# A change to a kernel

A Trainium2 kernel in Tile for eight cores. Each change is traced through the code before it is run; then its result is given, and at the end why.

## The reference

~~~python
import jax, jax.numpy as jnp
from jax import lax
import numpy as np
D_MODEL = 1024
BATCH = 1
SEQ = 1024
DEPTH = 1
GRID_W = 64
CTX_LEN = 256
N_Q_HEADS = 8
N_KV_HEADS = 2
HEAD_DIM = 64
GROUP = N_Q_HEADS // N_KV_HEADS
ATTN_DIM = N_Q_HEADS * HEAD_DIM
KV_DIM = N_KV_HEADS * HEAD_DIM
CONV_DIM = D_MODEL - ATTN_DIM
MIX_DIM = ATTN_DIM + CONV_DIM
CONV_K = 3
OFF_K = ATTN_DIM
OFF_V = OFF_K + KV_DIM
OFF_B = OFF_V + KV_DIM
OFF_C = OFF_B + CONV_DIM
OFF_U = OFF_C + CONV_DIM
MIX_IN_DIM = OFF_U + CONV_DIM
D_FF = 2816
N_MOD = 9
ROPE_THETA = 10000.0
Q_BLOCK = 128
ATTN_SCALE = HEAD_DIM ** -0.5
EPS = 1e-6
kernel_name = "hybrid_dit_attn_shortconv_macaron"
def rmsnorm(x, g):
    x32 = x.astype(jnp.float32)
    y = x32 * lax.rsqrt(jnp.mean(x32 * x32, axis=-1, keepdims=True) + EPS)
    return (y * g.astype(jnp.float32)).astype(x.dtype)
def modulate(h, shift, scale):
    return h * (1 + scale) + shift
def swiglu(h, w_in, w_out):
    gate, up = jnp.split(h @ w_in, 2, axis=-1)
    return (jax.nn.silu(gate) * up) @ w_out
def axial_rope_tables(n_tokens):
    rows = n_tokens // GRID_W
    row = jnp.repeat(jnp.arange(rows, dtype=jnp.float32), GRID_W)
    col = jnp.tile(jnp.arange(GRID_W, dtype=jnp.float32), rows)
    n_freq = HEAD_DIM // 4
    inv = ROPE_THETA ** (-jnp.arange(n_freq, dtype=jnp.float32) / n_freq)
    ang = jnp.concatenate([row[:, None] * inv, col[:, None] * inv], axis=-1)
    return jnp.cos(ang)[:, None, :], jnp.sin(ang)[:, None, :]
def apply_rope(x, cos, sin):
    xr = x.astype(jnp.float32).reshape(x.shape[:-1] + (HEAD_DIM // 2, 2))
    x0, x1 = xr[..., 0], xr[..., 1]
    out = jnp.stack([x0 * cos - x1 * sin, x0 * sin + x1 * cos], axis=-1)
    return out.reshape(x.shape).astype(x.dtype)
def gqa_softmax(q, k, v):
    s = jnp.einsum('bqkgd,bskd->bkgqs', q, k, preferred_element_type=jnp.float32) * ATTN_SCALE
    p = jax.nn.softmax(s, axis=-1).astype(v.dtype)
    return jnp.einsum('bkgqs,bskd->bqkgd', p, v)
def latent_attention(q, k, v, kc, vc):
    b, s = q.shape[:2]
    nb = s // Q_BLOCK
    k_all = jnp.concatenate([kc, k], axis=1)
    v_all = jnp.concatenate([vc, v], axis=1)
    qb = q.reshape(b, nb, Q_BLOCK, N_KV_HEADS, GROUP, HEAD_DIM).transpose(1, 0, 2, 3, 4, 5)
    o = lax.map(lambda qi: gqa_softmax(qi, k_all, v_all), qb)
    return o.transpose(1, 0, 2, 3, 4, 5).reshape(b, s, ATTN_DIM)
def context_attention(q, kc, vc):
    b, l = q.shape[:2]
    o = gqa_softmax(q.reshape(b, l, N_KV_HEADS, GROUP, HEAD_DIM), kc, vc)
    return o.reshape(b, l, ATTN_DIM)
def short_conv3(u, w):
    up = jnp.pad(u, ((0, 0), (1, 1), (0, 0)))
    return up[:, :-2] * w[0] + up[:, 1:-1] * w[1] + up[:, 2:] * w[2]
def split_heads(p, q_norm, k_norm):
    b, l = p.shape[:2]
    q = rmsnorm(p[..., :OFF_K].reshape(b, l, N_Q_HEADS, HEAD_DIM), q_norm)
    k = rmsnorm(p[..., OFF_K:OFF_V].reshape(b, l, N_KV_HEADS, HEAD_DIM), k_norm)
    v = p[..., OFF_V:OFF_B].reshape(b, l, N_KV_HEADS, HEAD_DIM)
    gb, gc, u = p[..., OFF_B:OFF_C], p[..., OFF_C:OFF_U], p[..., OFF_U:]
    return q, k, v, gb, gc, u
def setup_float32(seed: int = 0) -> dict:
    key = jax.random.key(0)
    ks = jax.random.split(key, 24)
    f32 = jnp.float32
    nrm = lambda k, shape, s: jax.random.normal(k, shape, f32) * s
    gain = lambda k, shape: 1.0 + 0.05 * jax.random.normal(k, shape, f32)
    return {
        "x": nrm(ks[0], (BATCH, SEQ, D_MODEL), 1.0),
        "c": nrm(ks[1], (BATCH, D_MODEL), 1.0),
        "ctx": nrm(ks[2], (BATCH, CTX_LEN, D_MODEL), 1.0),
        "c_ctx": nrm(ks[3], (D_MODEL,), 1.0),
        "w_ada": nrm(ks[4], (DEPTH, D_MODEL, N_MOD * D_MODEL), 0.5 * D_MODEL ** -0.5),
        "b_ada": nrm(ks[5], (DEPTH, N_MOD * D_MODEL), 0.02),
        "norm_ffn1": gain(ks[6], (DEPTH, D_MODEL)),
        "w_ffn1_in": nrm(ks[7], (DEPTH, D_MODEL, 2 * D_FF), D_MODEL ** -0.5),
        "w_ffn1_out": nrm(ks[8], (DEPTH, D_FF, D_MODEL), D_FF ** -0.5),
        "norm_mix": gain(ks[9], (DEPTH, D_MODEL)),
        "w_mix_in": nrm(ks[10], (DEPTH, D_MODEL, MIX_IN_DIM), D_MODEL ** -0.5),
        "q_norm": gain(ks[11], (DEPTH, HEAD_DIM)),
        "k_norm": gain(ks[12], (DEPTH, HEAD_DIM)),
        "conv_w": nrm(ks[13], (DEPTH, CONV_K, CONV_DIM), CONV_K ** -0.5),
        "attn_out_norm": gain(ks[14], (DEPTH, ATTN_DIM)),
        "conv_out_norm": gain(ks[15], (DEPTH, CONV_DIM)),
        "w_mix_out": nrm(ks[16], (DEPTH, MIX_DIM, D_MODEL), MIX_DIM ** -0.5),
        "norm_ffn2": gain(ks[17], (DEPTH, D_MODEL)),
        "w_ffn2_in": nrm(ks[18], (DEPTH, D_MODEL, 2 * D_FF), D_MODEL ** -0.5),
        "w_ffn2_out": nrm(ks[19], (DEPTH, D_FF, D_MODEL), D_FF ** -0.5),
        "final_norm": gain(ks[20], (D_MODEL,)),
    }
def reference_float32(x, c, ctx, c_ctx, w_ada, b_ada, norm_ffn1, w_ffn1_in, w_ffn1_out,
              norm_mix, w_mix_in, q_norm, k_norm, conv_w, attn_out_norm, conv_out_norm,
              w_mix_out, norm_ffn2, w_ffn2_in, w_ffn2_out, final_norm):
    b, s, d = x.shape
    cos, sin = axial_rope_tables(s)
    for l in range(DEPTH):
        update_ctx = l < DEPTH - 1
        m = (jax.nn.silu(c) @ w_ada[l] + b_ada[l]).reshape(b, 1, N_MOD, d)
        mc = (jax.nn.silu(c_ctx) @ w_ada[l] + b_ada[l]).reshape(1, 1, N_MOD, d)
        x = x + 0.5 * m[:, :, 2] * swiglu(modulate(rmsnorm(x, norm_ffn1[l]), m[:, :, 0], m[:, :, 1]),
                                          w_ffn1_in[l], w_ffn1_out[l])
        ctx = ctx + 0.5 * mc[:, :, 2] * swiglu(modulate(rmsnorm(ctx, norm_ffn1[l]), mc[:, :, 0], mc[:, :, 1]),
                                               w_ffn1_in[l], w_ffn1_out[l])
        px = modulate(rmsnorm(x, norm_mix[l]), m[:, :, 3], m[:, :, 4]) @ w_mix_in[l]
        pc = modulate(rmsnorm(ctx, norm_mix[l]), mc[:, :, 3], mc[:, :, 4]) @ w_mix_in[l]
        q, k, v, gb, gc, u = split_heads(px, q_norm[l], k_norm[l])
        qc, kc, vc, gbc, gcc, uc = split_heads(pc, q_norm[l], k_norm[l])
        a = latent_attention(apply_rope(q, cos, sin), apply_rope(k, cos, sin), v, kc, vc)
        sc = gb * short_conv3(gc * u, conv_w[l])
        mix = jnp.concatenate([rmsnorm(a, attn_out_norm[l]), rmsnorm(sc, conv_out_norm[l])], axis=-1)
        x = x + m[:, :, 5] * (mix @ w_mix_out[l])
        if update_ctx:
            ac = context_attention(qc, kc, vc)
            scc = gbc * short_conv3(gcc * uc, conv_w[l])
            mixc = jnp.concatenate([rmsnorm(ac, attn_out_norm[l]), rmsnorm(scc, conv_out_norm[l])], axis=-1)
            ctx = ctx + mc[:, :, 5] * (mixc @ w_mix_out[l])
            ctx = ctx + 0.5 * mc[:, :, 8] * swiglu(modulate(rmsnorm(ctx, norm_ffn2[l]), mc[:, :, 6], mc[:, :, 7]),
                                                   w_ffn2_in[l], w_ffn2_out[l])
        x = x + 0.5 * m[:, :, 8] * swiglu(modulate(rmsnorm(x, norm_ffn2[l]), m[:, :, 6], m[:, :, 7]),
                                          w_ffn2_in[l], w_ffn2_out[l])
    return rmsnorm(x, final_norm)
_drawn_inputs = setup_float32
def setup_float32(seed=0):
    import zlib
    import numpy as np
    out = dict(_drawn_inputs(seed))
    spreads = {}
    factors = {'ctx': 3.343,
     'norm_ffn1': 7.09,
     'norm_mix': 3.115,
     'q_norm': 8.0,
     'k_norm': 8.0,
     'attn_out_norm': 26.546,
     'conv_out_norm': 24.854,
     'norm_ffn2': 7.902}
    for name, (base, spread) in spreads.items():
        noise = np.random.default_rng([zlib.crc32(name.encode()), seed]).standard_normal(out[name].shape)
        drawn = base * np.exp(spread * noise) if base else spread * noise
        out[name] = __import__('jax').numpy.asarray(drawn.astype(out[name].dtype))
    for name, factor in factors.items():
        out[name] = (out[name] * factor).astype(out[name].dtype)
    return out
def setup_inputs():
    return {k: jnp.asarray(v).astype(jnp.bfloat16) for k, v in setup_float32(0).items()}
def reference(**inputs):
    out = reference_float32(**{k: v.astype(jnp.float32) for k, v in inputs.items()})
    return jax.tree.map(lambda v: v.astype(jnp.bfloat16), out)
~~~

## The kernel

This version passes the check below. Parts that the changes do not touch are left out, as marked.

~~~python
import numpy as np
import ml_dtypes
from concourse import mybir, bass
from concourse.libnrt import (
    PhysicalAddress,
    get_dma_mask_from_physical,
    logical_to_physical_core_id,
)
BF = mybir.dt.bfloat16
F16 = mybir.dt.float16
F32 = mybir.dt.float32
AF = mybir.ActivationFunctionType
ALU = mybir.AluOpType
AX = mybir.AxisListType.X
POOL = mybir.EngineType.Pool
EPS = 1e-6
IB = [(0, 2), (2, 5), (5, 8), (8, 11)]
SEND_AFTER = {3: (0, 4), 7: (4, 8), 9: (8, 10), 10: (10, 11)}
def input_shard_spec():
    return {"x": (None, ("core_a", "core_b"), None), "ctx": (None, ("core_a", "core_b"), None)}
def _tables():
    eye = np.eye(128, dtype=np.float32)
# ... lines 23 to 41 left out
def kernel(tc, ins, outs):
    nc = tc.nc
    V, S, P, T = nc.vector, nc.scalar, nc.gpsimd, nc.tensor
    G = [list(range(8))]
# ... lines 46 to 55 left out
    ORDERED = {mybir.EngineType.PE, mybir.EngineType.Activation, mybir.EngineType.DVE}
    def arms(n, peer):
        for arm in tc.SwitchCoreId([POOL], n=n):
            lg = arm.logical
            rank = lg % 8
            dst = peer(rank)
            if n == 128:
                pd = arm.pa.phys ^ 1
            else:
                pd = logical_to_physical_core_id(
                    (lg % 128) - rank + dst, arm.node_id_4, trn_type="TRN2"
                )
            pa = PhysicalAddress.from_phys(pd)
            mask = get_dma_mask_from_physical(arm.pa.phys % 128, pd)
            yield rank, arm.pa.rid, pa.pnc, mask
# ... lines 71 to 74 left out
    ):
        def ps(dt=F32, tag="ps"):
            return pp.tile([128, 512 if dt == F32 else 1024], dt, name=tag, tag=tag, bufs=6 if tag == "ps" else 2)
        bulks = []
        def load(out, in_, depth=3):
            d = nc.sync.dma_start(out=out, in_=in_)
            if len(bulks) >= depth:
                tc.add_manual_dep(
                    d.ins, bulks[-depth].ins.name,
                    mybir.DependencyInfo(mybir.DependencyClass.Sync, mybir.DependencyReason.DATA),
                    reason="pace",
                )
            bulks.append(d)
            return d
        adaA = cp.tile([128, 8, 4], F32, name="adaA")
        adaB = cp.tile([128, 8, 14], F32, name="adaB")
        recv1 = cp.tile([128, 11, 160], F16, name="recv1")
        KAB = cp.tile([128, 2, 8, 160], F16, name="KAB")
        KA, KB = KAB[:, 0], KAB[:, 1]
        vall = cp.tile([128, 8, 160], F16, name="vall")
        edges = cp.tile([128, 10, 8], F16, name="edges")
        h2r = recv1[:].rearrange("p a c -> p (a c)")[:, 0:1024].rearrange("p (t c) -> p t c", t=8)
        recv2 = KAB[:].rearrange("p a r c -> p (a r c)")[:, 0:1408].rearrange("p (t c) -> p t c", t=11)
        warm = cp.tile([128, 512], F16, name="warm", tag="gu")
# ... lines 99 to 104 left out
        ct = cp.tile([16, 128], BF, name="ct")
        nc.sync.dma_start(out=ct[0:8], in_=ins["c"].rearrange("o (t p) -> (o t) p", p=128))
        nc.sync.dma_start(out=ct[8:16], in_=ins["c_ctx"].rearrange("(t p) -> t p", p=128))
        cbf = cp.tile([128, 480], BF, name="cbf")
        S.dma_start(out=cbf[:], in_=dbf[:, :])
        idb, blk = cbf[:, 0:128], cbf[:, 256:384]
        xeo = cp.tile([128, 2, 1024], BF, name="xeo", tag="wgc")
        xce = cp.tile([64, 1024], BF, name="xce", tag="xc")
        xd, cd = ins["x"][0], ins["ctx"][0]
        S.dma_start(out=xeo[:, 0], in_=xd[0:128, :])
        S.dma_start(out=xeo[:, 1], in_=xd[128:256, :])
        S.dma_start(out=xce[:], in_=cd[:, :])
        prm0 = cp.tile([24, 128], BF, name="prm0")
        S.dma_start(out=prm0[0:16], in_=ins["b_ada"][:, 0:2048].rearrange("o (t p) -> (o t) p", p=128))
        S.dma_start(out=prm0[16:24], in_=ins["norm_ffn1"].rearrange("o (t p) -> (o t) p", p=128))
        c16 = cp.tile([128, 256], F16, name="c16")
        V.tensor_copy(c16[:], cbf[:, 0:256])
        idf, perm = c16[:, 0:128], c16[:, 128:256]
        sel16 = cp.tile([64, 64], F16, name="sel16")
        V.tensor_copy(sel16[:], cbf[0:64, bass.ds(jv * 32 + 384, 64)])
        selb = cp.tile([64, 32], BF, name="selb")
        V.tensor_copy(selb[:], cbf[0:64, bass.ds(jv * 32 + 384, 32)])
        prm = cp.tile([94, 128], BF, name="prm")
        def pin(inst, other, sync):
            tc.add_manual_dep(
                inst.ins, other.ins.name,
                mybir.DependencyInfo(
                    mybir.DependencyClass.Sync if sync else mybir.DependencyClass.NoSync, mybir.DependencyReason.DATA
                ),
                reason="order",
            )
            return inst
        def load_prm(behind):
            def ld(**kw):
                pin(P.dma_start(**kw), behind, True)
# ... lines 140 to 143 left out
            ld(
                out=prm[72:76].rearrange("t (h d) -> t h d", h=2),
                in_=ins["attn_out_norm"].rearrange("o (h t d) -> (o t) h d", h=2, d=64),
            )
            ld(out=prm[80:92], in_=ins["conv_w"][0].rearrange("w (t p) -> (w t) p", p=128))
            for r0, nm in ((92, "q_norm"), (93, "k_norm")):
                for hh in range(2):
                    ld(out=prm[r0:r0 + 1, hh * 64:hh * 64 + 64], in_=ins[nm][:, :])
        wada = ins["w_ada"][0].rearrange("(k p) f -> p k f", p=128)
        wA = cp.tile([128, 8, 256], BF, name="wA", tag="wkv")
        load(wA[:], wada[:, :, bass.ds(pid * 256, 256)])
        def load_win(w, depth):
            wv = w[0].rearrange("(k p) (h s n) -> p k h s n", p=128, h=2, s=2)
            tiles, todo = [], []
            for b, (a, e) in enumerate(IB):
                wt = cp.tile([128, 8, 2, (e - a) * 128], BF, name=f"win{b}", tag=f"win{b}")
                for kh in range(2):
                    for h in range(2):
                        todo.append((
                            wt[:, kh * 4:kh * 4 + 4, h, :],
                            wv[:, kh * 4:kh * 4 + 4, h, bass.ds(j, 1), a * 128:e * 128],
                        ))
                tiles.append(wt)
            def go(lo, hi, behind=None):
                for o, i in todo[lo:hi]:
                    d = load(o, i, depth)
                    if behind is not None:
                        pin(d, behind, True)
                        behind = None
            return tiles, go
        def load_wout(w, depth):
            wv = w[0].rearrange("(s k p) n -> p s k n", p=128, s=2)
            tiles = {}
            for ch in range(2):
                for half in range(2):
                    wt = cp.tile([128, 11, 512], BF, name=f"wo{half}{ch}", tag=f"wo{half}{ch}")
                    for a, e in ((0, 3), (3, 6), (6, 9), (9, 11)):
                        load(
                            wt[:, a:e, :],
                            wv[:, bass.ds(j if half == 0 else jo, 1), a:e, ch * 512:ch * 512 + 512],
                            depth,
                        )
                    tiles[half, ch] = wt
            return tiles
        win1, go1 = load_win(ins["w_ffn1_in"], 3)
        go1(0, 2)
        csx = cp.tile([128, 2, 128], F32, name="csx", tag="csx")
        onesb = cp.tile([128, 128], BF, name="onesb")
        V.memset(onesb[:], 1.0)
        onesh = cp.tile([128, 128], F16, name="onesh")
        V.memset(onesh[:], 1.0)
        c1 = cp.tile([128, 1], F32, name="c1")
        V.memset(c1[:], 1.0)
        ceps = cp.tile([128, 1], F32, name="ceps")
        V.memset(ceps[:], EPS)
        def rsq(out, in_, scale):
            S.activation(out, in_, AF.Ln, bias=ceps[0:out.shape[0]], scale=scale)
            S.activation(out, out, AF.Exp, scale=-0.5)
        def warmup(n):
            pw = ps()
            for _ in range(n):
                T.matmul(pw[:], warm[:, 0:128], warm[:], start=True, stop=True)
# ... lines 206 to 209 left out
        ) as cc:
            sems = list(cc.sems)
            def bcast(dst, src, pat):
                sem = sems.pop(0)
                inc = cc.remote_dma_broadcast_einops(dst, src, remote_sem=sem, repeat=pat)
                cc.wait_inc(sem, inc, acquire=[dst])
            def pair_send(dst, src):
                sem = sems.pop(0)
                for rank, rid, pnc, mask in arms(128, lambda r: r ^ 1):
                    cc.remote_dma(dst, src, remote_sem=sem, pid=pnc, routing_id=rid, dma_engine_mask=mask)
                cc.wait_inc(sem, 16, acquire=[dst])
            m = cp.tile([128, 72, 2], F32, name="m")
            def addb(lo, hi, src, b):
                V.tensor_tensor(
                    out=m[:, lo:hi, :], in0=src, in1=b.unsqueeze(2).to_broadcast([128, hi - lo, 2]), op=ALU.add,
                )
            def gains(chunk, norm, nm):
                g = cp.tile([128, 8, 2], F32, name=nm)
                V.scalar_tensor_tensor(
                    out=g[:], in0=m[:, chunk * 8:chunk * 8 + 8, :], scalar=1.0,
                    in1=norm.unsqueeze(2).to_broadcast([128, 8, 2]), op0=ALU.add, op1=ALU.mult,
                )
                return g
            xsel = cp.tile([128, 1024], BF, name="xsel", tag="xo")
            hbuf = cp.tile([128, 2816], F16, name="h", tag="h")
            h = hbuf[:, 0:2560].rearrange("p (t a c) -> p t a c", t=8, a=2)
            with tc.manual_schedule(engines=ORDERED):
# ... lines 237 to 239 left out
                se = cp.tile([128, 16], F32, name="se")
                S.activation(se[:], pc[:, 0:16], AF.Exp, scale=-1.0)
                V.tensor_scalar(se[:], se[:], 1e30, 1e30, op0=ALU.min, op1=ALU.min)
                ss = cp.tile([128, 2], F32, name="ss")
                ssc = cp.tile([64, 1], F32, name="ssc")
                j1 = wk.tile([128, 1024], F16, name="j1", tag="junk", bufs=1)
                j2 = wk.tile([128, 1024], F16, name="j2", tag="sg")
# ... lines 247 to 250 left out
                sc = cp.tile([128, 16], F16, name="sc")
# ... lines 252 to 255 left out
                for nm, jj in (("o", jv), ("p", jvo)):
                    xh = cp.tile([128, 1024], F16, name="xn" + nm, tag="xn" + nm)
# ... lines 258 to 266 left out
                sA = cp.tile([128, 4], F32, name="sA")
                sAc = V.tensor_copy(sA[:], pa[:, 0:4])
                bcast(adaA[:], sA[:], "R p f -> S p R f")
                xh = cp.tile([64, 1024], F16, name="xnc", tag="xnc")
# ... lines 271 to 286 left out
                pr0 = cp.tile([128, 24], F32, name="pr0")
# ... lines 288 to 293 left out
                EV = "x0 c0 x1 c1 c2 c3 x4 x5", "x2 x3 c4 c5 x6 c6 x7 c7"
                for step in range(8):
                    for eng in range(2):
# ... lines 297 to 304 left out
                        if eng == 0:
                            hv = V.tensor_scalar(dst, src, gs1[:, t, v:v + 1], m[:, t, v:v + 1], op0=ALU.mult, op1=ALU.add)
                        else:
                            S.activation(dst, src, AF.Identity, bias=m[:, t, v:v + 1], scale=gs1[:, t, v:v + 1])
            pin(V.tensor_copy(xsel[:].unsqueeze(1), xeo[:, bass.ds(jv, 1)]), hv, False)
            load_prm(hv)
            wB0 = cp.tile([128, 8, 512], BF, name="wB0", tag="wgb")
            wB1 = cp.tile([128, 8, 512], BF, name="wB1", tag="wu")
            load(wB0[:], wada[:, :, bass.ds(pid * 896 + 2048, 512)])
            load(wB1[:, :, 0:384], wada[:, :, bass.ds(pid * 896 + 2560, 384)])
            wout1 = load_wout(ins["w_ffn1_out"], 3)
            wmv = ins["w_mix_in"][0].rearrange("(k p) f -> p k f", p=128)
            wmx = {}
            for nm, c0, n in (("wkv", 512, 256), ("wq", 0, 512), ("wgc", 1280, 512), ("wu", 1792, 512), ("wgb", 768, 512)):
                wt = cp.tile([128, 8, n], BF, name=nm + "t", tag=nm)
                for kh in range(n // 256):
                    kk = 8 // (n // 256)
                    load(wt[:, kh * kk:kh * kk + kk], wmv[:, kh * kk:kh * kk + kk, c0:c0 + n])
                wmx[nm] = wt
            wmo = ins["w_mix_out"][0]
            wmot = cp.tile([128, 8, 1024], BF, name="wmot", tag="wmo")
# ... lines 326 to 331 left out
            def gated(g, u, n, hid_out):
                e = wk.tile([128, 320], F32, name="sg", tag="sg")
                S.activation(e[:, 0:n], g[:, 0:n], AF.Exp, scale=-1.0)
                V.tensor_scalar(e[:, 0:n], e[:, 0:n], 1e30, 1e30, op0=ALU.min, op1=ALU.min)
                S.activation(e[:, 0:n], e[:, 0:n], AF.Ln, bias=c1[:])
                S.activation(e[:, 0:n], e[:, 0:n], AF.Exp, scale=-1.0)
                V.tensor_tensor(out=e[:, 0:n], in0=e[:, 0:n], in1=g[:, 0:n], op=ALU.mult)
                return V.tensor_tensor(
                    out=hid_out, in0=e[:, 0:n].rearrange("p (a c) -> p a c", a=2),
                    in1=u[:, 0:n].rearrange("p (a c) -> p a c", a=2), op=ALU.mult,
                )
            sB = cp.tile([128, 14], F32, name="sB")
            xT = cp.tile([128, 8, 160], BF, name="xT", tag="xT")
            def ada_rest():
                pb_ = ps(tag="acc")
                for i in range(7):
                    w_, c0 = (wB0, i * 128) if i < 4 else (wB1, (i - 4) * 128)
                    for k in range(8):
                        T.matmul(pb_[:, 2 * i:2 * i + 2], w_[:, k, c0:c0 + 128], scv[:, k, :], start=(k == 0), stop=(k == 7))
                V.tensor_copy(sB[:], pb_[:, 0:14])
                bcast(adaB[:], sB[:], "R p f -> S p R f")
            def x_transposed():
                pb, pbc = ps(BF, "acc"), ps(tag="acc")
                for t in range(8):
                    T.transpose(pb[:, t * 128:t * 128 + 128], xsel[:, t * 128:t * 128 + 128], idb)
                    T.matmul(pbc[:, t * 32:t * 32 + 32], xce[:, t * 128:t * 128 + 128], selb[:], start=True, stop=True)
                V.tensor_copy(xT[:, :, 0:128], pb[:].rearrange("p (t c) -> p t c", t=8))
                V.tensor_copy(xT[:, :, 128:160], pbc[:, 0:256].rearrange("p (t c) -> p t c", t=8))
            hid = cp.tile([128, 2, 11, 160], F16, name="hid", tag="hid")
# ... lines 361 to 378 left out
            pr = cp.tile([128, 94], F32, name="pr")
# ... lines 380 to 383 left out
            gate1 = cp.tile([128, 8, 2], F32, name="gate1")
            V.tensor_scalar(gate1[:], m[:, 16:24, :], 0.5, None, op0=ALU.mult)
            gq, gk = pr[:, 92:93], pr[:, 93:94]
            cosq = cp.tile([128, 128], F16, name="cosq")
            sinq = cp.tile([128, 128], F16, name="sinq")
            gq8 = cp.tile([128, 1], F32, name="gq8")
# ... lines 390 to 392 left out
            cosk = cp.tile([128, 160], F16, name="cosk")
            sink = cp.tile([128, 160], F16, name="sink")
# ... lines 395 to 399 left out
            permq = cp.tile([128, 128], F16, name="permq")
            permk = cp.tile([128, 128], F16, name="permk")
            V.tensor_scalar(permq[:], perm, gq8[:], None, op0=ALU.mult)
            V.tensor_scalar(permk[:], perm, gk, None, op0=ALU.mult)
            qAB = cp.tile([128, 2, 512], F16, name="qAB", tag="xp")
# ... lines 405 to 407 left out
            nbx = cp.tile([128, 4, 65], BF, name="nbx")
            P.memset(nbx[:], 0.0)
            x1 = cp.tile([128, 8, 160], F32, name="x1", tag="x1")
            mid = cp.tile([128, 2816], F16, name="mid", tag="h")
# ... lines 412 to 416 left out
            for ch in range(2):
# ... lines 418 to 426 left out
                for q in range(4):
# ... lines 428 to 433 left out
                    sq = wk.tile([128, 160], BF, name="sq1", tag="sq1")
                    S.activation(sq[:], x1[:, t, :], AF.Square)
                    T.matmul(ss1[:, 0:160], onesb[:], sq[:], start=(t == 0), stop=(t == 7))
                    E = V if t == 7 else P
# ... lines 438 to 440 left out
            with tc.manual_schedule(engines=ORDERED | {POOL}):
                vaug = cp.tile([128, 10, 2, 128], F16, name="vaug", tag="hid")
                P.memset(vaug[:], 1.0)
                r1h = cp.tile([128, 160], F16, name="r1h")
                r1f = wk.tile([128, 160], F32, name="r1f", tag="tm")
                S.activation(r1f[:], ss1[:, 0:160], AF.Ln, bias=ceps[:], scale=1.0 / 1024)
                S.activation(r1h[:], r1f[:], AF.Exp, scale=-0.5)
                hm = cp.tile([128, 8, 160], F16, name="hm", tag="xT")
# ... lines 449 to 459 left out
                def zero(bank):
                    T.matmul(bank[:], zl, zb[32:64], start=True, stop=False, skip_group_check=True)
                def busy(n):
                    pw = ps()
                    for _ in range(n):
                        T.matmul(pw[:], idf, zb, start=True, stop=True)
# ... lines 466 to 475 left out
                def proj(w, p_, t0, t1):
                    for t in range(t0, t1):
                        for k in range(8):
                            T.matmul(p_[:, t * 128:t * 128 + 128], w[:, k, t * 128:t * 128 + 128], hm[:, k, 0:128], start=(k == 0), stop=(k == 7))
                ks = cp.tile([128, 160], F16, name="ks")
                vs = cp.tile([128, 160], F16, name="vs")
                kxb = wk.tile([128, 160], F16, name="kxb", bufs=1)
                ksq = wk.tile([128, 160], BF, name="ksq", tag="sq1")
                krr = wk.tile([128, 160], F32, name="krr", tag="tm")
                kt1 = wk.tile([128, 160], F32, name="kt1", tag="sg")
                kt2 = wk.tile([128, 160], F32, name="kt2", tag="sg")
# ... lines 487 to 499 left out
                qxb = wk.tile([128, 512], F16, name="qxb", tag="pT", bufs=3)
                qsq = wk.tile([128, 512], BF, name="qsq", tag="pT", bufs=3)
                win2, go2 = load_win(ins["w_ffn2_in"], 3)
                qrf = wk.tile([128, 512], F32, name="qrf", tag="sg")
                qrr = wk.tile([128, 512], F16, name="qrr", tag="pT", bufs=3)
                qt1 = wk.tile([128, 512], F16, name="qt1", tag="junk", bufs=1)
                qt2 = wk.tile([128, 512], F16, name="qt2", tag="sg")
# ... lines 507 to 510 left out
                wout2 = load_wout(ins["w_ffn2_out"], 3)
                P.tensor_tensor(out=f4(qt1[:]), in0=f4(qxb[:]), in1=bc4(cosq), op=ALU.mult)
                bcast(vall[:], vs[:], "R p f -> S p R f")
                gcp = ps()
                proj(wgc, gcp, 0, 2)
                qss, qpm = ps(), ps()
                T.matmul(qpm[:], permq[:], qxb[:], start=True, stop=True)
                T.matmul(qss[:], blk, qsq[:], start=True, stop=True)
                S.activation(qrf[:], qss[:], AF.Ln, bias=ceps[:], scale=1.0)
                S.activation(qrr[:], qrf[:], AF.Exp, scale=-0.5)
                V.tensor_tensor(out=f4(qt2[:]), in0=f4(qpm[:]), in1=bc4(sinq), op=ALU.mult)
                proj(wgc, gcp, 2, 4)
                gcs = wk.tile([128, 512], F16, name="gcs", tag="pT", bufs=3)
# ... lines 524 to 536 left out
                us = wk.tile([128, 512], F16, name="us", tag="pT", bufs=3)
                S.copy(us[:], up[:])
                gu = cp.tile([128, 4, 130], F16, name="gu", tag="gu")
# ... lines 540 to 543 left out
                es = cp.tile([128, 4, 2], F16, name="es")
                P.tensor_copy(es[:], gu[:, :, 1:129:127])
                bcast(edges[:, 1:9, :], es[:].rearrange("p t c -> p (t c)"), "R p f -> S p R f")
                gbs = cp.tile([128, 512], F16, name="gbs", tag="csx")
# ... lines 548 to 552 left out
                mx = cp.tile([128, 4, 2, 3], F32, name="mx")
                aT = cp.tile([128, 4, 128], F32, name="aT", tag="xnc")
                ag = cp.tile([128, 4, 128], F16, name="ag", tag="xc")
                asq = cp.tile([128, 4, 128], BF, name="asq", tag="xo")
                CH = ((0, 512), (512, 1024), (1024, 1280))
                P1 = [(kv, c) for c in range(3) for kv in range(2)]
                def score(n):
                    t, i = divmod(n, 6)
                    kv, c = P1[i]
                    a, e = CH[c]
                    sp = ps()
                    T.matmul(sp[:, 0:e - a], qf[kv][:, t * 128:t * 128 + 128], Kf[kv][:, a:e], start=True, stop=True)
                    V.reduce_max(mx[:, t, kv, c:c + 1], sp[:, 0:e - a], axis=AX)
                    if i == 5:
                        maxrow(t)
                def maxrow(t):
                    V.tensor_reduce(nbx[:, t, 0:1], mx[:, t, 1, :], axis=AX, op=ALU.max, negate=True)
                    V.tensor_reduce(nbx[:, t, 64:65], mx[:, t, 0, :], axis=AX, op=ALU.max, negate=True)
                def rows(t):
                    rp = ps()
                    T.matmul(rp[0:65, 0:128], nbx[:, t, :], idb, start=True, stop=True)
                    cq = slice(t * 128, t * 128 + 128)
                    S.copy(qA[64:65, cq], rp[64:65, 0:128])
                    S.copy(qB[0:1, cq], rp[0:1, 0:128])
                def vtrans(b):
                    pv = ps(F16)
                    for i in range(5):
                        kt = b * 5 + i
                        T.transpose(pv[:, i * 128:i * 128 + 128], vflat[:, kt * 128:kt * 128 + 128], idf)
                    S.copy(vaug[:, b * 5:b * 5 + 5, :, 0:64], pv[:, 0:640].rearrange("p (i g c) -> p i g c", i=5, g=2))
# ... lines 583 to 597 left out
                def conv_edges():
                    V.tensor_copy(gu[:, :, 0:1], ev[:, bass.ds(pidv, 1), :, 1:2].rearrange("p r t c -> p (r t) c"))
                    V.tensor_copy(gu[:, :, 129:130], ev[:, bass.ds(pidv + 2, 1), :, 0:1].rearrange("p r t c -> p (r t) c"))
                scx = cp.tile([128, 4, 128], F32, name="scx", tag="xnp")
                scn = cp.tile([128, 4, 128], F16, name="scn")
                def conv():
                    cv = ps()
                    for t in range(4):
                        for w in range(3):
                            T.matmul(cv[:, t * 128:t * 128 + 128], dcv[:, 4 * w + t], gu[:, t, w:w + 128], start=(w == 0), stop=(w == 2))
                    V.tensor_tensor(out=scx[:].rearrange("p t c -> p (t c)"), in0=cv[:], in1=gbs[:], op=ALU.mult)
                def conv_square():
                    sq = wk.tile([128, 512], BF, name="csq", tag="sg")
                    S.activation(sq[:], scx[:].rearrange("p t c -> p (t c)"), AF.Square)
                    return sq
                def conv_norm(sq):
                    sp = ps()
                    for t in range(4):
                        T.matmul(sp[:, 0:128], onesb[:], sq[:, t * 128:t * 128 + 128], start=(t == 0), stop=(t == 3))
                    rr = wk.tile([128, 128], F32, name="crr", tag="tm")
                    rsq(rr[:], sp[:, 0:128], 1.0 / 512)
                    for t in range(4):
                        P.tensor_scalar(scx[:, t], scx[:, t], pr[:, 76 + t:77 + t], None, op0=ALU.mult)
                    P.tensor_tensor(out=scn[:], in0=scx[:], in1=rr[:].unsqueeze(1).to_broadcast([128, 4, 128]), op=ALU.mult)
                accs = {}
                lis = {}
                def finish_l(t):
                    acc = accs[t]
                    li = wk.tile([64, 256], F32, name="li", tag="li", bufs=1)
                    if t == 3:
                        V.reciprocal(li[:], acc[64:128, 0:256])
                    else:
                        S.activation(li[:], acc[64:128, 0:256], AF.Ln)
                        S.activation(li[:], li[:], AF.Exp, scale=-1.0)
                    lis[t] = li
# ... lines 633 to 645 left out
                ptx = wk.tile([128, 2, 512], F16, name="ptx", tag="junk", bufs=1)
                pts = {}
                def st_(n):
                    t, g = divmod(n, 5)
                    st = ps()
                    for b in range(4):
                        kv, kt = divmod(g * 4 + b, 10)
                        T.matmul(
                            st[:, b * 128:b * 128 + 128], Kf[kv][:, kt * 128:kt * 128 + 128],
                            qf[kv][:, t * 128:t * 128 + 128], start=True, stop=True,
                        )
                    pt_ = ptx[:, n % 2] if n % 4 > 1 else wk.tile([128, 512], F16, name="pT", tag="pT", bufs=3)[:]
                    S.activation(pt_, st[:], AF.Exp)
                    pts[n] = pt_
                def pv_(n):
                    t, g = divmod(n, 5)
                    if g == 0:
                        accs[t] = ps(tag="acc")
                    for b in range(4):
                        kv, kt = divmod(g * 4 + b, 10)
                        T.matmul(
                            accs[t][:, kv * 128:kv * 128 + 128], vaug[:, kt, kv, :], pts[n][:, b * 128:b * 128 + 128],
                            start=(kt == 0), stop=(kt == 9),
                        )
                    if g == 4:
                        finish_l(t)
# ... lines 672 to 698 left out
                def mixout(src, w, last):
                    for t in range(8):
                        for k in range(4):
                            T.matmul(
                                yb[t // 4][:, (t % 4) * 128:(t % 4) * 128 + 128], w[:, k, t * 128:t * 128 + 128], src[:, k],
                                start=False, stop=(last and k == 3), skip_group_check=True,
                            )
# ... lines 706 to 709 left out
                raf = wk.tile([128, 128], F32, name="raf", tag="tm")
                ra = wk.tile([128, 128], F16, name="ra")
                S.activation(raf[:], ssa[:, 0:128], AF.Ln, bias=ceps[:], scale=1.0 / 512)
                S.activation(ra[:], raf[:], AF.Exp, scale=-0.5)
                an = cp.tile([128, 4, 128], F16, name="an", tag="gu")
# ... lines 715 to 719 left out
                x2 = cp.tile([128, 8, 128], F32, name="x2", tag="wkv")
                x2g = cp.tile([128, 8, 128], F16, name="x2g", tag="xp")
                ss2 = ps(tag="acc")
                for t in range(8):
# ... lines 724 to 727 left out
                    sq = wk.tile([128, 160], BF, name="sq1", tag="sq1")
# ... lines 729 to 735 left out
                r2f = wk.tile([128, 128], F32, name="r2f", tag="tm")
                r2h = wk.tile([128, 128], F16, name="r2h", tag="ra")
                S.activation(r2f[:], ss2[:, 0:128], AF.Ln, bias=ceps[:], scale=1.0 / 1024)
                S.activation(r2h[:], r2f[:], AF.Exp, scale=-0.5)
                h2 = cp.tile([128, 8, 128], F16, name="h2", tag="xno")
                for t in range(0, 8, 4):
                    for q in range(t, t + 4, 2):
                        V.tensor_tensor(
                            out=h2[:, q:q + 2], in0=x2g[:, q:q + 2], in1=r2h[:].unsqueeze(1).to_broadcast([128, 2, 128]), op=ALU.mult
                        )
                        V.tensor_scalar(h2[:, q], h2[:, q], m[:, 48 + q, 0:1], None, op0=ALU.add)
                        S.activation(h2[:, q + 1], h2[:, q + 1], AF.Identity, bias=m[:, 49 + q, 0:1])
                    pair_send(h2r[:, t:t + 4, :], h2[:, t:t + 4, :])
            hid2 = cp.tile([128, 2, 11, 128], F16, name="hid2", tag="wu")
            gus = {}
            finA = cp.tile([128, 8, 512], F16, name="finA", tag="wgb")
            finB = cp.tile([128, 8, 512], F16, name="finB", tag="wgc")
            def f2in(b, i, half):
                if half == 0:
                    gus[i] = ps(), ps()
                cols = slice((i - IB[b][0]) * 128, (i - IB[b][0]) * 128 + 128)
                src = (h2, h2r)[half]
                for h_ in range(2):
                    for k in range(8):
                        T.matmul(
                            gus[i][h_][:, half * 128:half * 128 + 128], win2[b][:, k, h_, cols], src[:, k],
                            start=(k == 0), stop=(k == 7),
                        )
            def token_major():
                x2h = cp.tile([128, 8, 128], F16, name="x2h", tag="xc")
                P.tensor_copy(x2h[:], x2[:])
                xt2 = cp.tile([128, 1024], F16, name="xt2", tag="xnp")
                pb = ps(F16, "acc")
                for t in range(8):
                    T.transpose(pb[:, t * 128:t * 128 + 128], x2h[:, t], idf)
                S.copy(xt2[:], pb[:])
                m8 = cp.tile([128, 1024], F32, name="m8", tag="wq")
                for b in range(2):
                    pm = ps(tag="acc")
                    for t in range(4):
                        dg = wk.tile([128, 128], F16, name="dg")
                        V.tensor_scalar(dg[:], idf, m[:, 64 + b * 4 + t, 0:1], 0.5, op0=ALU.mult, op1=ALU.mult)
                        T.matmul(pm[:, t * 128:t * 128 + 128], onesh[:], dg[:], start=True, stop=True)
                    S.copy(m8[:, b * 512:b * 512 + 512], pm[:])
                return xt2, m8
            for b, (a, e) in enumerate(IB):
                for i in range(a, e):
                    if i == 0:
                        f2in(0, 0, 0)
                        f2in(0, 1, 0)
                    if i > 1:
                        f2in(b, i, 0)
                    f2in(b, i, 1)
                    done = gated(*gus[i], 256, hid2[:, :, i, :])
                    if i in SEND_AFTER:
                        s, t = SEND_AFTER[i]
# ... lines 792 to 794 left out
                    if i in (3, 7):
                        pin(P.memset((finA if i == 3 else finB)[:], 0.0), done, True)
        r3s = cp.tile([128, 8, 2], F32, name="r3s")
        P.memset(r3s[:], 0.0)
        fnB = cp.tile([128, 1024], BF, name="fnB", tag="xo")
        nc.sync.dma_start(out=fnB[:], in_=ins["final_norm"][:].partition_broadcast(128))
        x3 = cp.tile([128, 1024], F32, name="x3", tag="wkv")
        xf = cp.tile([128, 1024], F16, name="xf", tag="xno")
        s3 = cp.tile([128, 3], F32, name="s3")
        r3 = cp.tile([128, 2], F32, name="r3")
        V.memset(r3[:], 1.0)
        part = cp.tile([128, 1], F32, name="part")
        with tc.collective(replica_groups=G, shared_outs=[finA[:], finB[:], r3s[:]], sems=4) as cc:
            sems = list(cc.sems)
            def gather(dst, src):
                sem = sems.pop(0)
                for rank, rid, pnc, mask in arms(512, lambda r: 0):
                    if rank == 0:
                        cc.wait_entry_barrier(synchronizes=[finA[:], finB[:], r3s[:]])
                        cc.wait_inc(sem, RECV0, acquire=[dst])
                    else:
                        cc.remote_dma(dst[:, rank], src, remote_sem=sem, pid=pnc, routing_id=rid, dma_engine_mask=mask)
            for pi, (c0, c1_) in enumerate(((0, 512), (512, 896), (896, 1024))):
                o = ps()
                ch, a = c0 // 512, c0 % 512
                n = c1_ - c0
                for half in range(2):
                    for k in range(11):
                        lhs = hid2[:, 0, k, :] if half == 0 else recv2[:, k, :]
                        T.matmul(o[:, 0:n], lhs, wout2[half, ch][:, k, a:a + n], start=(half == 0 and k == 0), stop=(half == 1 and k == 10))
                cs_ = slice(c0, c1_)
                V.tensor_tensor(out=x3[:, cs_], in0=o[:, 0:n], in1=m8[:, cs_], op=ALU.mult)
                V.tensor_tensor(out=x3[:, cs_], in0=x3[:, cs_], in1=xt2[:, cs_], op=ALU.add)
                junk = wk.tile([128, 1024], F16, name="junk", tag="junk", bufs=1)
                S.activation(junk[:, 0:n], x3[:, cs_], AF.Square, accum_out=s3[:, pi:pi + 1])
                V.tensor_tensor(out=xf[:, cs_], in0=x3[:, cs_], in1=fnB[:, cs_], op=ALU.mult)
                gather((finA, finB)[ch][:, :, a:a + n], xf[:, cs_])
                if pi == 1:
                    V.tensor_tensor(out=part[:], in0=s3[:, 0:1], in1=s3[:, 1:2], op=ALU.add)
                    V.tensor_scalar(part[:], part[:], 1.0 / 1024, EPS, op0=ALU.mult, op1=ALU.add)
            S.activation(r3[:, 0:1], s3[:, 2:3], AF.Ln, bias=part[:], scale=1.0 / 1024)
            S.activation(r3[:, 0:1], r3[:, 0:1], AF.Exp, scale=-0.5)
            gather(r3s[:], r3[:])
            od = outs[0][0]
            obA = cp.tile([128, 4, 1024], BF, name="obA", tag="win0")
            obB = cp.tile([128, 4, 1024], BF, name="obB", tag="win1")
            for r in range(8):
                ob = (obA, obB)[r // 4][:, r % 4]
                if r == 0:
                    V.tensor_scalar(ob, xf[:], r3[:, 0:1], None, op0=ALU.mult)
                elif r % 3 == 2:
                    S.mul(ob[:, 0:512], finA[:, r], r3s[:, r, 0:1])
                    S.mul(ob[:, 512:1024], finB[:, r], r3s[:, r, 0:1])
                else:
                    V.tensor_scalar(ob[:, 0:512], finA[:, r], r3s[:, r, 0:1], None, op0=ALU.mult)
                    V.tensor_scalar(ob[:, 512:1024], finB[:, r], r3s[:, r, 0:1], None, op0=ALU.mult)
                nc.sync.dma_start(out=od[r * 128:r * 128 + 128, :], in_=ob)
RECV0 = 3 * 16 + 4 * 8
~~~

## The check

Each version is built for the chip and then run in the instruction-level simulator with its race detector on. The run must end, and the outputs must be finite and agree with the reference within bounds. A version can fail by a data race, a semaphore race, a deadlock, NaN or inf, wrong values, a read of memory that it has not written, or a refusal by the build. The simulator fills memory that was never written with NaN and refuses most reads of bytes that still belong to an earlier tile. Tile gives a tile its slot at its first write; tiles of one tag take their slots in the order in which the code first writes them, while other ready work may be reordered; a deadlock over slots is found when the kernel is built.

## Change 1, to the kernel above

~~~diff
--- before.py
+++ after.py
@@ -152,6 +152,14 @@
         wada = ins["w_ada"][0].rearrange("(k p) f -> p k f", p=128)
         wA = cp.tile([128, 8, 256], BF, name="wA", tag="wkv")
         load(wA[:], wada[:, :, bass.ds(pid * 256, 256)])
+        def batch(todo, depth):
+            def go(lo, hi, behind=None):
+                for o, i in todo[lo:hi]:
+                    d = load(o, i, depth)
+                    if behind is not None:
+                        pin(d, behind, True)
+                        behind = None
+            return go
         def load_win(w, depth):
             wv = w[0].rearrange("(k p) (h s n) -> p k h s n", p=128, h=2, s=2)
             tiles, todo = [], []
@@ -164,27 +172,20 @@
                             wv[:, kh * 4:kh * 4 + 4, h, bass.ds(j, 1), a * 128:e * 128],
                         ))
                 tiles.append(wt)
-            def go(lo, hi, behind=None):
-                for o, i in todo[lo:hi]:
-                    d = load(o, i, depth)
-                    if behind is not None:
-                        pin(d, behind, True)
-                        behind = None
-            return tiles, go
+            return tiles, batch(todo, depth)
         def load_wout(w, depth):
             wv = w[0].rearrange("(s k p) n -> p s k n", p=128, s=2)
-            tiles = {}
+            tiles, todo = {}, []
             for ch in range(2):
                 for half in range(2):
                     wt = cp.tile([128, 11, 512], BF, name=f"wo{half}{ch}", tag=f"wo{half}{ch}")
                     for a, e in ((0, 3), (3, 6), (6, 9), (9, 11)):
-                        load(
+                        todo.append((
                             wt[:, a:e, :],
                             wv[:, bass.ds(j if half == 0 else jo, 1), a:e, ch * 512:ch * 512 + 512],
-                            depth,
-                        )
+                        ))
                     tiles[half, ch] = wt
-            return tiles
+            return tiles, batch(todo, depth)
         win1, go1 = load_win(ins["w_ffn1_in"], 3)
         go1(0, 2)
         csx = cp.tile([128, 2, 128], F32, name="csx", tag="csx")
@@ -312,7 +313,8 @@
             wB1 = cp.tile([128, 8, 512], BF, name="wB1", tag="wu")
             load(wB0[:], wada[:, :, bass.ds(pid * 896 + 2048, 512)])
             load(wB1[:, :, 0:384], wada[:, :, bass.ds(pid * 896 + 2560, 384)])
-            wout1 = load_wout(ins["w_ffn1_out"], 3)
+            wout1, gow1 = load_wout(ins["w_ffn1_out"], 3)
+            gow1(0, 16)
             wmv = ins["w_mix_in"][0].rearrange("(k p) f -> p k f", p=128)
             wmx = {}
             for nm, c0, n in (("wkv", 512, 256), ("wq", 0, 512), ("wgc", 1280, 512), ("wu", 1792, 512), ("wgb", 768, 512)):
@@ -508,7 +510,8 @@
                 bc4 = lambda a: a[:].unsqueeze(1).to_broadcast([128, 4, 128])
                 S.copy(qxb[:], qps[:])
                 go2(0, 16, S.activation(qsq[:], qps[:], AF.Square))
-                wout2 = load_wout(ins["w_ffn2_out"], 3)
+                wout2, gow2 = load_wout(ins["w_ffn2_out"], 3)
+                gow2(0, 9)
                 P.tensor_tensor(out=f4(qt1[:]), in0=f4(qxb[:]), in1=bc4(cosq), op=ALU.mult)
                 bcast(vall[:], vs[:], "R p f -> S p R f")
                 gcp = ps()
@@ -744,12 +747,14 @@
                             out=h2[:, q:q + 2], in0=x2g[:, q:q + 2], in1=r2h[:].unsqueeze(1).to_broadcast([128, 2, 128]), op=ALU.mult
                         )
                         V.tensor_scalar(h2[:, q], h2[:, q], m[:, 48 + q, 0:1], None, op0=ALU.add)
-                        S.activation(h2[:, q + 1], h2[:, q + 1], AF.Identity, bias=m[:, 49 + q, 0:1])
+                        hl = S.activation(h2[:, q + 1], h2[:, q + 1], AF.Identity, bias=m[:, 49 + q, 0:1])
                     pair_send(h2r[:, t:t + 4, :], h2[:, t:t + 4, :])
+            gow2(9, 16, hl)
             hid2 = cp.tile([128, 2, 11, 128], F16, name="hid2", tag="wu")
             gus = {}
             finA = cp.tile([128, 8, 512], F16, name="finA", tag="wgb")
-            finB = cp.tile([128, 8, 512], F16, name="finB", tag="wgc")
+            finB32 = cp.tile([128, 8, 257], F32, name="finB", tag="wgc")
+            finB = finB32[:].bitcast(F16)
             def f2in(b, i, half):
                 if half == 0:
                     gus[i] = ps(), ps()
@@ -783,7 +788,8 @@
                     if i == 0:
                         f2in(0, 0, 0)
                         f2in(0, 1, 0)
-                    if i > 1:
+                        f2in(1, 2, 0)
+                    if i > 2:
                         f2in(b, i, 0)
                     f2in(b, i, 1)
                     done = gated(*gus[i], 256, hid2[:, :, i, :])
@@ -793,28 +799,28 @@
                     if i == 5:
                         xt2, m8 = token_major()
                     if i in (3, 7):
-                        pin(P.memset((finA if i == 3 else finB)[:], 0.0), done, True)
-        r3s = cp.tile([128, 8, 2], F32, name="r3s")
-        P.memset(r3s[:], 0.0)
+                        pin(P.memset((finA if i == 3 else finB32)[:], 0.0), done, True)
+        r3s = finB32[:, :, 256:257]
         fnB = cp.tile([128, 1024], BF, name="fnB", tag="xo")
         nc.sync.dma_start(out=fnB[:], in_=ins["final_norm"][:].partition_broadcast(128))
         x3 = cp.tile([128, 1024], F32, name="x3", tag="wkv")
-        xf = cp.tile([128, 1024], F16, name="xf", tag="xno")
+        xf32 = cp.tile([128, 513], F32, name="xf", tag="xno")
+        xf = xf32[:].bitcast(F16)
         s3 = cp.tile([128, 3], F32, name="s3")
-        r3 = cp.tile([128, 2], F32, name="r3")
-        V.memset(r3[:], 1.0)
+        r3 = xf32[:, 512:513]
+        r3l = cp.tile([128, 1], F32, name="r3l")
         part = cp.tile([128, 1], F32, name="part")
-        with tc.collective(replica_groups=G, shared_outs=[finA[:], finB[:], r3s[:]], sems=4) as cc:
+        with tc.collective(replica_groups=G, shared_outs=[finA[:], finB32[:]], sems=3) as cc:
             sems = list(cc.sems)
             def gather(dst, src):
                 sem = sems.pop(0)
                 for rank, rid, pnc, mask in arms(512, lambda r: 0):
                     if rank == 0:
-                        cc.wait_entry_barrier(synchronizes=[finA[:], finB[:], r3s[:]])
+                        cc.wait_entry_barrier(synchronizes=[finA[:], finB32[:]])
                         cc.wait_inc(sem, RECV0, acquire=[dst])
                     else:
                         cc.remote_dma(dst[:, rank], src, remote_sem=sem, pid=pnc, routing_id=rid, dma_engine_mask=mask)
-            for pi, (c0, c1_) in enumerate(((0, 512), (512, 896), (896, 1024))):
+            for pi, (c0, c1_) in enumerate(((0, 512), (512, 832), (832, 1024))):
                 o = ps()
                 ch, a = c0 // 512, c0 % 512
                 n = c1_ - c0
@@ -828,25 +834,26 @@
                 junk = wk.tile([128, 1024], F16, name="junk", tag="junk", bufs=1)
                 S.activation(junk[:, 0:n], x3[:, cs_], AF.Square, accum_out=s3[:, pi:pi + 1])
                 V.tensor_tensor(out=xf[:, cs_], in0=x3[:, cs_], in1=fnB[:, cs_], op=ALU.mult)
-                gather((finA, finB)[ch][:, :, a:a + n], xf[:, cs_])
+                if pi < 2:
+                    gather((finA, finB)[ch][:, :, a:a + n], xf[:, cs_])
                 if pi == 1:
                     V.tensor_tensor(out=part[:], in0=s3[:, 0:1], in1=s3[:, 1:2], op=ALU.add)
                     V.tensor_scalar(part[:], part[:], 1.0 / 1024, EPS, op0=ALU.mult, op1=ALU.add)
-            S.activation(r3[:, 0:1], s3[:, 2:3], AF.Ln, bias=part[:], scale=1.0 / 1024)
-            S.activation(r3[:, 0:1], r3[:, 0:1], AF.Exp, scale=-0.5)
-            gather(r3s[:], r3[:])
+            S.activation(r3l[:], s3[:, 2:3], AF.Ln, bias=part[:], scale=1.0 / 1024)
+            S.activation(r3, r3l[:], AF.Exp, scale=-0.5)
+            gather(finB32[:, :, 160:257], xf32[:, 416:513])
             od = outs[0][0]
             obA = cp.tile([128, 4, 1024], BF, name="obA", tag="win0")
             obB = cp.tile([128, 4, 1024], BF, name="obB", tag="win1")
             for r in range(8):
                 ob = (obA, obB)[r // 4][:, r % 4]
                 if r == 0:
-                    V.tensor_scalar(ob, xf[:], r3[:, 0:1], None, op0=ALU.mult)
+                    V.tensor_scalar(ob, xf[:, 0:1024], r3, None, op0=ALU.mult)
                 elif r % 3 == 2:
                     S.mul(ob[:, 0:512], finA[:, r], r3s[:, r, 0:1])
-                    S.mul(ob[:, 512:1024], finB[:, r], r3s[:, r, 0:1])
+                    S.mul(ob[:, 512:1024], finB[:, r, 0:512], r3s[:, r, 0:1])
                 else:
                     V.tensor_scalar(ob[:, 0:512], finA[:, r], r3s[:, r, 0:1], None, op0=ALU.mult)
-                    V.tensor_scalar(ob[:, 512:1024], finB[:, r], r3s[:, r, 0:1], None, op0=ALU.mult)
+                    V.tensor_scalar(ob[:, 512:1024], finB[:, r, 0:512], r3s[:, r, 0:1], None, op0=ALU.mult)
                 nc.sync.dma_start(out=od[r * 128:r * 128 + 128, :], in_=ob)
 RECV0 = 3 * 16 + 4 * 8
~~~

### Trace

1. The hunks in order, without judgement.
   - `batch(todo, depth)` is a new closure. It carries the old body of `go`.
   - `load_win` returns `batch(todo, depth)`. `load_wout` collects 16 entries in `todo` and returns tiles and go. Tags are `wo00`, `wo10`, `wo01`, `wo11`.
   - `gow1(0, 16)` for the first FFN. `gow2(0, 9)` early, then `gow2(9, 16, hl)` for the second.
   - `finB` becomes `finB32` `[128, 8, 257]` F32 in tag `wgc`, with an F16 view of 514 columns.
   - `f2in(1, 2, 0)` moves forward, and the loop guard becomes `i > 2`. This touches the six `ps` banks.
   - `r3s` becomes column 256 of `finB32`. `xf` becomes a view of `xf32` `[128, 513]` in tag `xno`. `r3` is `xf32` column 512, and `r3l` is new.
   - `shared_outs` has two entries and `sems=3`. Chunks become 512, 320 and 192 wide.
   - The last gather carries F32 columns, and the output loop uses sliced views.

2. The refactor of the loads. `load_wout` nests `ch`, `half` and four row ranges, so entries 0–3 are `wo00`, 4–7 `wo10`, 8–11 `wo01` and 12–15 `wo11`. Each stored pair is a computed destination and source; nothing is read later from a loop variable. `batch` takes `depth` as an argument. `gow1(0, 16)` issues the same 16 loads in the same order and place. Entry counts 9 + 7 = 16 cover the second FFN with no gap or repeat.

3. Can the delayed half of `wout2` hang or be read early? Entry 8, the first write of `wo01`, needs the first-FFN tile of that tag to be released; its readers ran in the FFN1 output, before any of this. Entry 9 is pinned behind `hl`, the last `S.activation` of the `h2` loop (t=4, q=6, column 7). `hl` needs `x2g` and `r2h`, neither of which depends on `wout2`. The pacing edge of entry 9 goes to the third load before it, entry 6, already issued. No later load feeds `hl`. The readers are `wout2[half, ch][:, k, a:a + n]` at the very end, and Tile orders them after the writes. `hl` is bound at function level, so it exists after the `with`. No cycle appears.

4. Do six `ps` banks suffice for the early `f2in(1, 2, 0)`? At i=0, pairs 0, 1 and 2 take 2 banks each: 6 of `bufs=6`. Then `f2in(0, 0, 1)` writes pair 0 again and `gated` reads it, which frees it. At i=1, `i > 2` is false; pair 1 gets its second half and is consumed. At i=2, b=1, the second half goes to `gus[2]` with columns (2−2)·128 = 0..128 of `win2[1]`, the same slice as the early call. At i=3, `f2in(1, 3, 0)` takes a new pair in the slots pair 0 gave up. At i=10, b=3, columns (10−8)·128 = 256..384 as before. No i in 0..10 misses a half.

5. Is there a hold-and-wait over those slots? The early six tiles are written from `h2` alone. The second halves wait for `h2r` from the peer, whose send comes from `pair_send`, already issued before in code order and needing no `ps` bank. `token_major` uses tag `acc`. So pair 0 is always released without needing a seventh bank. Earlier `ps` tiles finish with the attention phase; their readers do not depend on this loop.

6. Do accumulation bits survive? By the Trainium skill's PSUM page, `first_mm` clears bits of the whole bank, not data. Half 0's group in a bank is closed at k=7 before half 1 starts in that bank, and each `gus[i][h_]` is its own bank. Pair 2's groups therefore cannot disturb pairs 0 and 1.

7. The layout of `finB32`. A row is 257·4 = 1028 bytes, 514 F16. Data fills F16 columns 0..512, that is F32 columns 0..256, and the statistic sits in F32 column 256. Chunk 1: c0=512, ch=1, a=0, n=320 sends `xf[:, 512:832]` to `finB[:, rank, 0:320]`, F32 columns 0..160. The last gather sends `xf32[:, 416:513]`, F16 832..1026, to F32 columns 160..257, F16 320..514. Both sides have 97 F32. Column 832 of the row maps to 832−512 = 320, which agrees, and source column 512 (`r3`) lands on destination column 256 (`r3s`).

8. Are the source bytes written before the last send? F16 columns 832..1024 are written by `V.tensor_tensor` at pi=2. Column 512 in F32 is written by `S.activation(r3, r3l[:], AF.Exp, scale=-0.5)`. Both precede the gather in code and both are in `xf32`, so the send carries both as dependencies. `r3l` is written by the Ln first; its bias `part` is formed at pi=1 from `s3` columns 0 and 1, and column 2 comes at pi=2. The three squares cover 512 + 320 + 192 = 1024.

9. Does something race with an earlier send? The pi=1 send reads F16 512..832, while the later writes touch 832..1026. They are disjoint. `obA` for r=0 only reads `xf`.

10. Semaphores. Gathers are issued at pi=0, at pi=1 and once at the end: three pops from `sems=3`. Each waits for `RECV0` = 80. That count follows the senders' masks: the old program used it for both a 512-column and a 2-column payload, so width does not enter it. Each gather has its own semaphore, so increments of one cannot meet another's wait.

11. Are the consumers covered? On rank 0, `finA[:, r]` needs the first acquire; `finB[:, r, 0:512]` overlaps the second (0..320) and the third (320..514); `r3s` lies in the third. All three `wait_inc` precede the output loop. On the other cores `finB32` holds the zeros of `P.memset`, which covers 257 columns including 256, so `r3s` is 0 there and finite. The memset stands before the collective, and `shared_outs` lists `finB32[:]`, so the entry barrier covers the bytes of the removed `r3s` too.

12. Operands. Scalars `r3` and `r3s[:, r, 0:1]` are `[128, 1]` F32 at 4-byte offsets (1028·r + 1024, and 2048). F16 views start on even bytes. `xf[:, 0:1024]` gives 1024 columns for `ob`. The matmul right sides end at a + n = 320 and 320 + 192 = 512, inside the 512-wide tile, and outputs fit one bank. F32 to F32 sends involve no cast. The 388-byte rows fall under the skill's 512-byte line-rate size; the DMA page mentions read-modify-write there. The removed `r3s` rows of 8 bytes were smaller still. That leaves no ordering claim the kernel relies on beyond the semaphores.

13. Space. `wgc` grows from 8192 to 8224 bytes and `xno` from 2048 to 2080 after padding. `r3s` gives back 64, and `r3l` replaces `r3`. Net growth is about zero.

14. Weighing: no fault was found. The riskiest new access is the merged send `gather(finB32[:, :, 160:257], xf32[:, 416:513])`, mixing F16 and F32 views of one tile. It closes on `xf = xf32[:].bitcast(F16)`, which keeps both writers in the tile the send reads, and on 97 matching columns. The remaining doubt is how the builder treats a view that changes element size in a shared output. The forecast is a pass.

Verdict before the run: it passes the check (chance of passing: 86 in 100).

### Result

The version passed the check.

## Why change 1 passed

A near version produced NaN or inf:

~~~text
concourse.bass_interp.WorkerFailure: Worker process crashed during simulation: 2 (exit code 1), 3 (exit code 1), 4 (exit code 1), 5 (exit code 1), 6 (exit code 1), 8 (exit code 1)
Worker 2 raised bass_rust.NonfiniteError: xf_3627 has 3 nan elements, 0.01208118556701031%
(The other workers' errors are in this exception's `raised`, and on stderr.)
~~~

From that version to this one:

~~~diff
--- before.py
+++ after.py
@@ -754,5 +754,6 @@
             gus = {}
             finA = cp.tile([128, 8, 512], F16, name="finA", tag="wgb")
-            finB = cp.tile([128, 8, 514], F16, name="finB", tag="wgc")
+            finB32 = cp.tile([128, 8, 257], F32, name="finB", tag="wgc")
+            finB = finB32[:].bitcast(F16)
             def f2in(b, i, half):
                 if half == 0:
@@ -799,15 +800,16 @@
                         xt2, m8 = token_major()
                     if i in (3, 7):
-                        pin(P.memset((finA if i == 3 else finB)[:], 0.0), done, True)
-        r3s = finB[:, :, 512:514].bitcast(F32)
+                        pin(P.memset((finA if i == 3 else finB32)[:], 0.0), done, True)
+        r3s = finB32[:, :, 256:257]
         fnB = cp.tile([128, 1024], BF, name="fnB", tag="xo")
         nc.sync.dma_start(out=fnB[:], in_=ins["final_norm"][:].partition_broadcast(128))
         x3 = cp.tile([128, 1024], F32, name="x3", tag="wkv")
-        xf = cp.tile([128, 1026], F16, name="xf", tag="xno")
+        xf32 = cp.tile([128, 513], F32, name="xf", tag="xno")
+        xf = xf32[:].bitcast(F16)
         s3 = cp.tile([128, 3], F32, name="s3")
-        r3 = xf[:, 1024:1026].bitcast(F32)
+        r3 = xf32[:, 512:513]
         r3l = cp.tile([128, 1], F32, name="r3l")
         part = cp.tile([128, 1], F32, name="part")
-        with tc.collective(replica_groups=G, shared_outs=[finA[:], finB[:]], sems=3) as cc:
+        with tc.collective(replica_groups=G, shared_outs=[finA[:], finB32[:]], sems=3) as cc:
             sems = list(cc.sems)
             def gather(dst, src):
@@ -815,5 +817,5 @@
                 for rank, rid, pnc, mask in arms(512, lambda r: 0):
                     if rank == 0:
-                        cc.wait_entry_barrier(synchronizes=[finA[:], finB[:]])
+                        cc.wait_entry_barrier(synchronizes=[finA[:], finB32[:]])
                         cc.wait_inc(sem, RECV0, acquire=[dst])
                     else:
@@ -840,5 +842,5 @@
             S.activation(r3l[:], s3[:, 2:3], AF.Ln, bias=part[:], scale=1.0 / 1024)
             S.activation(r3, r3l[:], AF.Exp, scale=-0.5)
-            gather(finB[:, :, 320:514], xf[:, 832:1026])
+            gather(finB32[:, :, 160:257], xf32[:, 416:513])
             od = outs[0][0]
             obA = cp.tile([128, 4, 1024], BF, name="obA", tag="win0")
~~~

The most fragile place is the merged last send. `r3` is an F32 statistic stored beside F16 data, and one transfer carries both. In the near version that transfer was `gather(finB[:, :, 320:514], xf[:, 832:1026])`, read as F16. The two half-words of each `r3` value then counted as F16 elements. A half-word whose five exponent bits are all ones, with a nonzero fraction, is an F16 NaN, although the F32 value is finite.

The message fits this read: 3 elements at 0.0120812 % means 24832 elements, which is 128 × 194, and 1026 − 832 = 194. The instruction is not named, so the send is the likely reader. The low half-words are the likely culprits.

Here `gather(finB32[:, :, 160:257], xf32[:, 416:513])` moves the same bytes as 97 F32 elements. `r3` is read as itself. Two finite F16 values read as one F32 cannot be NaN or inf: that needs eight ones in the exponent field, which include all five F16 exponent bits.

The rule is from the message: finiteness is judged in the dtype of the access. The copied bytes would be equal on a chip (not run). In the kernel before the change, `r3s` and `r3` were separate F32 tiles with their own `gather(r3s[:], r3[:])`.

The trace in hindsight. Recounted: 97 columns on both sides, 388 bytes, three pops for `sems=3`, RECV0 = 48 + 32 = 80, padding net zero.

Steps 7, 8 and 11 decided layout, writers and acquires. Step 14 named the right access, but closed it on `xf = xf32[:].bitcast(F16)` keeping both writers in one tile. The near version also had one tile, so that does not separate the two. Why reading `r3` and the F16 data through an F32 view stays finite was not asked.

Step 10's "follows the senders' masks" is a guess, since the mask helper's result is not printed. The pass settles, for the simulator, the doubt about the element-size view in a shared output.

To carry over. When an F32 value is packed beside F16 data so that one transfer carries both, check the dtype of the access pattern that reads them: an F16 view can turn halves of a finite F32 into NaN for the checker, while an F32 view of finite F16 pairs cannot.
